# A change to a kernel

A Trainium2 kernel in raw Bass. Each change is traced through the code before it is run; then its result is given, and at the end why.

## The inputs

From the reference program:

~~~python
D_MODEL = 1024
BATCH = 1
SEQ = 1024
DEPTH = 1
DEC_BATCH = 8
DEC_SEQ = 8
PAST_LEN = 1024
PAGE_SIZE = 128
M_HEADS = 4
M_DQK = 128
M_DV = D_MODEL // M_HEADS
M_CHUNK = 64
A_HEADS = 16
A_KV = 4
A_HD = D_MODEL // A_HEADS
A_GROUP = A_HEADS // A_KV
WINDOW = 128
WIN_CACHE = min(WINDOW, PAST_LEN)
D_FF = 4 * D_MODEL
EPS = 1e-6
F_BIAS = 3.0
_SIZES = (M_HEADS * M_DQK, M_HEADS * M_DQK, M_HEADS * M_DV, M_HEADS * M_DV, M_HEADS, M_HEADS,
          A_HEADS * A_HD, A_KV * A_HD, A_KV * A_HD, D_MODEL, D_MODEL)
D_IN = 2 * M_HEADS * M_DQK + 2 * M_HEADS * M_DV + 2 * M_HEADS + A_HEADS * A_HD + 2 * A_KV * A_HD + 2 * D_MODEL
kernel_name = 'hybrid_mlstm_swa_sink_decoder_step'
_drawn_inputs = setup_inputs
def setup_inputs(seed: int = 0) -> dict:
    key = jax.random.key(seed)
    ks = jax.random.split(key, 20)
    nrm = lambda k, shape, scale: jax.random.normal(k, shape, jnp.float32) * scale
    b_i = nrm(ks[9], (DEPTH, M_HEADS), 0.1)
    b_f = F_BIAS + nrm(ks[10], (DEPTH, M_HEADS), 0.5)
    return {
        'x_prompt': nrm(ks[0], (BATCH, SEQ, D_MODEL), 1.0),
        'x_sample': nrm(ks[1], (DEC_BATCH, DEC_SEQ, D_MODEL), 1.0),
        'state_C': nrm(ks[2], (DEPTH, DEC_BATCH, M_HEADS, M_DQK, M_DV), 0.3),
        'state_n': nrm(ks[3], (DEPTH, DEC_BATCH, M_HEADS, M_DQK), 1.0),
        'state_m': jax.random.uniform(ks[4], (DEPTH, DEC_BATCH, M_HEADS), jnp.float32, -1.0, 1.0),
        'cache_k': nrm(ks[5], (DEPTH, DEC_BATCH, WIN_CACHE, A_KV, A_HD), 1.0),
        'cache_v': nrm(ks[6], (DEPTH, DEC_BATCH, WIN_CACHE, A_KV, A_HD), 1.0),
        'norm_attn': 1.0 + nrm(ks[7], (DEPTH, D_MODEL), 0.02),
        'w_in': nrm(ks[8], (DEPTH, D_MODEL, D_IN), D_MODEL ** -0.5),
        'b_gate': jnp.concatenate([b_i, b_f], axis=-1),
        'mlstm_norm': 1.0 + nrm(ks[11], (DEPTH, M_HEADS * M_DV), 0.02),
        'sinks': nrm(ks[12], (DEPTH, A_HEADS), 0.5),
        'w_out': nrm(ks[13], (DEPTH, D_MODEL, D_MODEL), D_MODEL ** -0.5),
        'norm_mlp': 1.0 + nrm(ks[14], (DEPTH, D_MODEL), 0.02),
        'w_up': nrm(ks[15], (DEPTH, D_MODEL, D_FF), D_MODEL ** -0.5),
        'w_down': nrm(ks[16], (DEPTH, D_FF, D_MODEL), D_FF ** -0.5),
        'norm_final': 1.0 + nrm(ks[17], (D_MODEL,), 0.02),
    }
def setup_inputs(seed=0):
    import zlib
    import numpy as np
    out = dict(_drawn_inputs(seed))
    spreads = {}
    factors = {'mlstm_norm': 21.572, 'sinks': 200.0, 'norm_mlp': 9.047, 'norm_final': 23.528}
    for name, (base, spread) in spreads.items():
        noise = np.random.default_rng([zlib.crc32(name.encode()), seed]).standard_normal(out[name].shape)
        drawn = base * np.exp(spread * noise) if base else spread * noise
        out[name] = __import__('jax').numpy.asarray(drawn.astype(out[name].dtype))
    for name, factor in factors.items():
        out[name] = (out[name] * factor).astype(out[name].dtype)
    return out
~~~

## The kernel

This version passes the check below. Parts that the changes do not touch are left out, as marked.

~~~python
from contextlib import ExitStack
import concourse.bass as bass
# ... lines 3 to 8 stand in the diff
D = 1024
SEQ = 1024
NSEQ = 8
DSEQ = 8
T = SEQ + NSEQ * DSEQ
NT = (T + P - 1) // P
KT = D // P
MH = 4
# ... lines 17 to 19 left out
HD = 64
NKV = 4
GRP = 4
# ... lines 23 to 25 left out
BIG = 1e30
C_MQ = 0
C_MK = C_MQ + MH * DK
C_MV = C_MK + MH * DK
C_MO = C_MV + MH * DV
C_GATE = C_MO + MH * DV
C_AQ = C_GATE + 2 * MH
C_AK = C_AQ + D
C_AV = C_AK + NKV * HD
C_GA = C_AV + NKV * HD
C_GB = C_GA + D
WCOLS = 256
BLK = KT * (WCOLS + 8)
CHUNKS = [(0, 384), (384, 384), (768, 320)]
QK_SCALE = float(DK) ** -0.5
ATT_SCALE = float(HD) ** -0.5
NG = FF // WCOLS
def rows_of(i):
    return P if i < NT - 1 else T - P * (NT - 1)
# ... lines 45 to 52 left out
BLOCKS = block_list()
NPROJ = len(BLOCKS) - 4
# ... lines 55 to 57 left out
FIRST_UNIT = [sum(n_units(x) for x in range(b)) for b in range(NPROJ + 1)]
PROJ_UNITS = FIRST_UNIT[NPROJ]
OUT_UNITS = 4 * NT
B_MLP = len(BLOCKS)
RING = 3
# ... lines 63 to 73 left out
def spread(units, slots):
    n, out, at = sum(slots), [], 0
    for k in range(len(slots)):
        upto = -(-len(units) * sum(slots[:k + 1]) // n)
        out.append(units[at:upto])
        at = upto
# ... lines 80 to 86 left out
def ml_fills(units, first):
    parts = spread(units, [first] + [n for x in SLOTS for n in x])
    out, at = [], 1
# ... lines 90 to 99 left out
def samples_before(s):
    p, x = divmod(s, NT)
    return p + (x > SAMPLE_AT)
def pairs_in(x):
    return {SAMPLE_AT: (0, 1)}.get(x, (x - SAMPLE_AT + 1,) if x > SAMPLE_AT else ())
PAIRS = NSEQ
def pairs_before(s):
    p, x = divmod(s, NT)
    return p * PAIRS + sum(len(pairs_in(y)) for y in range(x))
# ... lines 109 to 114 stand in the diff
        for _u in range(n_units(_b)):
            GATES[_b, _u] = len(GATES)
def layer_kernel(nc, x_prompt, x_sample, state_C, state_n, state_m, cache_k, cache_v, norm_attn, w_in, b_gate,
                 mlstm_norm, sinks, w_out, norm_mlp, w_up, w_down, norm_final,
# ... lines 119 to 132 left out
    with ctx:
# ... lines 134 to 138 left out
        def sem(name):
            return ctx.enter_context(nc.semaphore(name))
        bank = [ctx.enter_context(nc.psum_tensor(f"bank{n}", [P, 512], F32)) for n in range(8)]
        ident = sb("ident", [P, P])
# ... lines 143 to 155 left out
        sink_b = sb("sink_b", [P, 16])
# ... lines 157 to 164 left out
        with s:
# ... lines 166 to 182 left out
            with ExitStack() as s2:
                a2 = scope_alloc(s2)
# ... lines 185 to 194 left out
            row_f = a("row_f", [MH, T])
            row_t = a("row_t", [MH, T])
            row_b = a("row_b", [MH, T])
            row_m = a("row_m", [MH, T])
            row_x = a("row_x", [MH, T])
            row_r = a("row_r", [MH, T])
            q4 = a("q4", [P, T])
        vaug = (vaug0, vaug1)
        with ExitStack() as s:
# ... lines 204 to 216 stand in the diff
                a2 = scope_alloc(s2)
                kc = a2("kc", [P, 2, NKV * HD])
                vc = a2("vc", [P, 2, NKV * HD])
                kcT = a2("kcT", [P, 2, 2, P])
                sprob = a2("sprob", [P, 2, 192])
                spT = a2("spT", [P, 2, P])
                o2 = a2("o2", [P, P])
                qsmp = a2("qsmp", [P, 2, NSEQ, GRP, DSEQ])
# ... lines 225 to 241 left out
        consts = sem("consts")
# ... lines 243 to 249 left out
        free_a = sem("free_a")
# ... lines 251 to 290 left out
        cin_out = [sem(f"cin_out{n}") for n in range(2)]
        pc_out = sem("pc_out")
        at_s = sem("at_s")
        at_m = sem("at_m")
# ... lines 295 to 300 stand in the diff
        at_o = sem("at_o")
        kc_in = [sem(f"kc_in{n}") for n in range(2)]
        vc_in = [sem(f"vc_in{n}") for n in range(2)]
        mask_made = sem("mask_made")
# ... lines 305 to 353 left out
        def cols(i):
            return slice(i * P, i * P + rows_of(i))
        def done_before(b):
            if b < NPROJ:
                return gemm_a, FIRST_UNIT[b + 1]
            return gemm_v, NT * (b - NPROJ + 1)
        S_PER = NT
        AQ_BLOCKS = (12, 14)
        GB_BLOCKS = (24, 25)
        def out_ring(m):
# ... lines 364 to 369 stand in the diff
        @block.sync
        def _(sp):
            def load_block(b):
                kind = BLOCKS[b][0]
                if b >= 2:
                    sp.wait_ge(*done_before(b - 2))
                r = raw[:, b % 2, 0:KT * WCOLS].rearrange("p (k c) -> p k c", k=KT)
# ... lines 377 to 381 left out
                elif kind in ("v", "mk", "mq", "av", "ak"):
                    c0 = {"v": C_MV, "mk": C_MK, "mq": C_MQ, "av": C_AV, "ak": C_AK}[kind]
                    c0 += WCOLS * (BLOCKS[b][1] if len(BLOCKS[b]) > 1 else 0)
                    sp.dma_start(r, w_in_k[:, :, c0:c0 + WCOLS]).then_inc(raw_in[b % 2], 16)
                elif kind == "out":
                    cq = BLOCKS[b][1]
                    src = w_out[0].rearrange("(p h g c) n -> h p c g n", p=2, h=2, g=GRP)
                    for h in range(2):
                        for p in range(2):
                            sp.dma_start(r[64 * h:64 * h + 64, GRP * p:GRP * p + GRP, :],
                                         src[h, p, :, :, cq * WCOLS:(cq + 1) * WCOLS]).then_inc(raw_in[b % 2], 16)
                else:
                    c0 = {"aq": C_AQ, "mo": C_MO, "ga": C_GA, "gb": C_GB}[kind]
                    _, p, gg = BLOCKS[b]
                    for h in range(2):
                        for g in range(2):
                            at = c0 + (2 * p + h) * 256 + (2 * gg + g) * HD
                            sp.dma_start(r[:, :, (2 * g + h) * HD:(2 * g + h + 1) * HD],
                                         w_in_k[:, :, at:at + HD]).then_inc(raw_in[b % 2], 16)
            def small(dst, src):
                sp.dma_start(dst, src, allow_slow_non_contiguous=True).then_inc(const_in, 16)
# ... lines 403 to 440 left out
            def load_bc(s):
# ... lines 442 to 445 left out
                for q in range(2):
                    sp.dma_start(bc[:, s % 2, 2 * q:2 * q + 2, 0:rows_of(i)],
                                 gate_rows[q, 2 * p:2 * p + 2, cols(i)].unsqueeze(0)
                                 .broadcast_to([P, 2, rows_of(i)])).then_inc(bc_in[s % 2], 16)
# ... lines 450 to 505 left out
            def sampled(fills):
# ... lines 507 to 530 left out
                sp.dma_start(p_v[0, 0].rearrange("t h d -> t (h d)"), avn[:, NT - 2, :]).then_inc(out_dma, 16)
                for s in range(NSEQ):
                    at = slice(s * DSEQ, (s + 1) * DSEQ)
                    sp.dma_start(s_k[0, s, WIN - DSEQ:].rearrange("t h d -> t (h d)"),
                                 kout[at, 1, :]).then_inc(out_dma, 16)
                    sp.dma_start(s_v[0, s, WIN - DSEQ:].rearrange("t h d -> t (h d)"),
                                 avn[at, NT - 1, :]).then_inc(out_dma, 16)
# ... lines 538 to 556 left out
            def up_dma(g, slot):
                sp.dma_start(raw[:, slot, 0:KT * WCOLS].rearrange("p (k c) -> p k c", k=KT),
                             w_up_k[:, :, bass.ds(g * WCOLS, WCOLS)]).then_inc(raw_in[slot], 16)
# ... lines 560 to 566 left out
            sp.wait_ge(gemm_a, PROJ_UNITS + UP_UNITS)
            dn_dma(0)
            with sp.Fori(2, NG) as g:
                sp.wait_ge(gemm_a, g * UP_UNITS + PROJ_UNITS)
# ... lines 571 to 575 left out
            sp.wait_ge(gemm_a, PROJ_UNITS + UP_UNITS * NG)
# ... lines 577 to 588 left out
        def _(pe):
            def tr(out, in_, rows):
                return nc.tensor.transpose(out, in_, ident[0:rows, 0:rows])
            def norm_transposes(t, src):
# ... lines 593 to 595 left out
                for h in range(2):
# ... lines 597 to 599 left out
                    for k in range(4):
                        last = tr(bank[4 + n % 4][:, k * P:k * P + rows],
                                  src[0:rows, i % 2, (4 * h + k) * P:(4 * h + k + 1) * P], rows)
                    last.then_inc(norm_tp, 1)
# ... lines 604 to 611 stand in the diff
                    (w, x), k = PASSES[step // KT], step % KT
                    if u == 0 and step == 2 * KT:
# ... lines 614 to 626 stand in the diff
                pe.wait_ge(free_a, NT)
                def part(b, at, tiles, c):
                    for x, i in enumerate(tiles):
                        last = tr(bank[b][0:MH, at + x * P:at + x * P + rows_of(i)],
                                  gnat[0:rows_of(i), i, c:c + MH], rows_of(i))
                    return last
                pe.wait_ge(norm_lo, 2 * NT)
                part(4, 0, range(0, 4), 0).then_inc(gate_tp, 1)
                part(5, 0, range(4, 8), 0).then_inc(gate_tp, 1)
                part(6, 0, [8], 0)
                part(6, 64, [8], MH).then_inc(gate_tp, 1)
                part(7, 0, range(0, 4), MH).then_inc(gate_tp, 1)
                pe.wait_ge(gate_ev, 1)
                part(4, 0, range(4, 8), MH).then_inc(gate_tp, 1)
# ... lines 641 to 726 left out
            def mlstm(p):
                pe.wait_ge(free_a, FIRST_UNIT[4 * p + 4])
# ... lines 729 to 735 left out
                for x in range(NT):
# ... lines 737 to 749 left out
                        ml_pair(s, pairs[1])
                        fill(slots[x][2])
                    if x + 1 < NT:
                        ml_scores(s + 1)
# ... lines 754 to 780 stand in the diff
                if pair == NB:
# ... lines 782 to 797 stand in the diff
                pe.wait_ge(kc_in[b % 2], 16 * (b // 2 + 1))
                if b >= 1:
                    pe.wait_ge(sk_e, b)
                for p in range(2):
                    last = tr(bank[3][:, p * P:(p + 1) * P], kc[:, b % 2, p * P:(p + 1) * P], P)
                last.then_inc(sk_t, 1)
            def ss_scores(b):
# ... lines 805 to 807 left out
                    pe.wait_ge(ss_m, b)
                for kv in range(NKV):
                    p, half = divmod(kv, 2)
                    at = slice(64 * half, 64 * half + 64)
# ... lines 812 to 818 stand in the diff
                if b >= 1:
                    pe.wait_ge(ss_te, b)
                tr(bank[5][:, 0:P], sprob[:, b % 2, 0:P], P)
                tr(bank[5][0:64, P:2 * P], sprob[:, b % 2, P:192], P).then_inc(ss_t, 1)
            def ss_values(b):
# ... lines 824 to 828 left out
                nc.tensor.matmul(bank[6][:, 0:256], spT[0:64, 1, :], avn[0:64, NT - 1, :], start=False,
                                 stop=True).then_inc(ss_v, 1)
            def ss_outputs(b):
                pe.wait_ge(ss_o2, b + 1)
                if b >= 1:
# ... lines 834 to 849 stand in the diff
                        fill(fills[n + 1])
                        at_transposes(u)
                    if n % 2:
# ... lines 853 to 862 stand in the diff
                pe.wait_ge(at_o, NB)
                ss_keys(0)
                ss_scores(0)
                pe.wait_ge(ko_e, 2)
# ... lines 867 to 878 left out
            def attention():
                pe.wait_ge(ml_te, 2 * S_PER)
                pe.wait_ge(ml_sc, 2 * PAIRS)
                pe.wait_ge(consts, 4)
# ... lines 883 to 888 left out
            pe.wait_ge(consts, 1)
# ... lines 890 to 923 left out
            def up_unit(g, u, slot, hslot):
                tile, (c0, cn) = u // 3, CHUNKS[u % 3]
                n = hslot * UP_UNITS + u
                pe.wait_ge(free_a, g * UP_UNITS + (PROJ_UNITS + u - 3))
# ... lines 928 to 939 left out
            def down(g, wait_b, slot, hslot):
                pe.wait_ge(w_lo_done, wait_b)
                pe.wait_ge(lo_done, g * UP_UNITS + UP_UNITS)
                for n, i in enumerate(DN_ORDER):
                    if i == NT - 1:
                        passes, at = ((w_hi, hid_hi), (w_lo, hid_hi)), slice(SEQ, SEQ + P)
                    else:
                        passes, at = ((w_hi, hid_hi), (w_hi, hid_lo), (w_lo, hid_hi)), cols(i)
# ... lines 948 to 983 left out
        def _(act):
            chain = [0]
            def link(ins):
                chain[0] += 1
                ins.then_inc(act_chain, 1)
                act.wait_ge(act_chain, chain[0])
            def split(b, half=None):
                act.wait_ge(raw_in[b % 2], RAW_AT[b])
                at = part_cols(b, half)
                nc.scalar.activation(w_hi[:, b % 2, at], raw[:, b % 2, at], ACT.Copy)\
                    .then_inc(w_hi_half if half == 0 else w_hi_done, 1)
            def square(t, src, to):
# ... lines 996 to 998 left out
                ins = nc.scalar.activation(to[0:rows, :], src, ACT.Square,
                                           accum_out=stat[0:rows, t // NT, t % NT:t % NT + 1])
                ins.then_inc(norm_sq, 1)
            def round_x(t):
                i = t % NT
                for h in range(2):
                    n = 2 * t + h
                    act.wait_ge(norm_tp, n + 1)
                    if t >= NT and h == 0:
                        act.wait_ge(gemm_v, 3 * NT + i + 1)
                    nc.scalar.activation(xT_hi[:, 4 * h:4 * h + 4, cols(i)], half_view(4 + n % 4, rows_of(i)),
                                         ACT.Copy).then_inc(norm_hi, 1)
# ... lines 1011 to 1017 stand in the diff
                    off = 8 if b == 0 else 0
                    if b == 0:
                        nc.scalar.activation(gnat[0:r, u, :], src[0:r, 0:8], ACT.Copy)
                    if b == 4 and u == 0:
# ... lines 1022 to 1024 left out
                    nc.scalar.activation(dst, src[0:r, off:off + DV], ACT.Copy).then_inc(free_a, 1)
                elif kind == "av":
# ... lines 1027 to 1030 left out
                    nc.scalar.activation(avn[0:r, u, :], src[0:r, 0:WCOLS], ACT.Copy).then_inc(free_a, 1)
                elif kind == "ak":
                    tile, (c0, cn) = u // 3, CHUNKS[u % 3]
                    if u == 0:
                        act.wait_ge(cin_out[0], 64)
# ... lines 1036 to 1045 stand in the diff
                        j = BLOCKS[b][1] * GRP + 2 * BLOCKS[b][2] + tile
                        dst = aqT[:, j, c0:c0 + cn]
                    else:
                        dst = (mk if kind == "mk" else mq)(BLOCKS[b][1], tile, slice(c0, c0 + cn))
                    nc.scalar.activation(dst, src[:, 0:cn], ACT.Copy,
                                         scale=QK_SCALE if kind == "mq" else 1.0).then_inc(free_a, 1)
                else:
                    c0, cn = CHUNKS[u % 3]
# ... lines 1054 to 1056 left out
                    nc.scalar.activation(sig[:, m % 2, 0:cn], src[:, 0:cn], ACT.Tanh, scale=0.5).then_inc(free_a, 1)
            def gate_rows_act():
                act.wait_ge(const_in, 16 * 9)
                def row(dst, at, n, b, c, bias, wait):
                    act.wait_ge(gate_tp, wait)
                    return nc.scalar.activation(dst[:, at:at + n], bank[b][0:MH, c:c + n], ACT.Identity,
                                                bias=bias[:, :])
# ... lines 1064 to 1072 left out
                nc.scalar.activation(row_t[:, :], row_t[:, :], ACT.Ln, bias=1.0).then_inc(gate_ln, 1)
            def gate_exps():
                act.wait_ge(gate_arg, 1)
                nc.scalar.activation(row_t[:, :], row_t[:, :], ACT.Exp).then_inc(gate_exp, 1)
                nc.scalar.activation(q4[64:64 + MH, :], row_m[:, :], ACT.Exp, scale=-1.0).then_inc(gate_exp, 1)
                nc.scalar.activation(q4[96:96 + MH, :], row_i[:, :], ACT.Exp).then_inc(gate_exp, 1)
            def ml_weights(s):
                n = rows_of(tile_of_step(s))
                act.wait_ge(ml_wa, s + 1)
                nc.scalar.activation(wgt[0:n, s % 2, :, 0:n], wgt[0:n, s % 2, :, 0:n], ACT.Exp).then_inc(ml_we, 1)
            def ml_keys(s):
# ... lines 1084 to 1092 left out
                for hh in range(2):
                    ins = nc.scalar.activation(kw[0:n, s % 2, hh, :], bank[4][0:n, hh * P:(hh + 1) * P], ACT.Copy,
                                               scale=nat[0:n, i, 3, 2 * p + hh:2 * p + hh + 1])
                ins.then_inc(ml_kw, 1)
            def ml_second(s):
# ... lines 1098 to 1105 left out
                nc.scalar.activation(hh_b[0:n, s % 2, :, 0, :], by_group(bank[6][0:n, 0:DV]), ACT.Copy,
                                     scale=small[0:n, s % 2, 2:3]).then_inc(ml_h0, 1)
                for hh in range(2):
# ... lines 1109 to 1111 left out
                    ins = nc.scalar.activation(by_group(hjunk[0:n, :]), hh_b[0:n, s % 2, :, hh, :], ACT.Square,
                                               accum_out=small[0:n, s % 2, 4 + hh:5 + hh])
# ... lines 1114 to 1125 left out
            def mlstm_act(p):
# ... lines 1127 to 1131 left out
                for x in range(NT):
# ... lines 1133 to 1140 left out
                    if x == SAMPLE_AT:
                        fill(slots[x][2])
                    if x + 1 < NT:
                        ml_keys(s + 1)
# ... lines 1145 to 1165 stand in the diff
                nc.scalar.activation(aqT[:, p * GRP:(p + 1) * GRP, cols(i)], half_view(7, P), ACT.Copy).then_inc(at_o, 1)
            def ss_keys(b):
                act.wait_ge(sk_t, b + 1)
                if b >= 2:
                    act.wait_ge(ss_s, b - 1)
                nc.scalar.activation(kcT[:, b % 2, :, :], bank[3][:, 0:256].rearrange("c (p w) -> c p w", p=2),
                                     ACT.Copy).then_inc(sk_e, 1)
            def ss_exps(b):
                act.wait_ge(ss_m, b + 1)
                nc.scalar.activation(sst[:, b % 2, 3:4], sst[:, b % 2, 3:4], ACT.Exp)
                nc.scalar.activation(sprob[:, b % 2, :], sprob[:, b % 2, :], ACT.Exp, bias=sst[:, b % 2, 2:3],
                                     scale=ATT_SCALE, accum_out=sst[:, b % 2, 4:5]).then_inc(ss_e, 1)
            def ss_pT(b):
# ... lines 1179 to 1182 left out
                nc.scalar.activation(spT[0:64, 1, :], bank[5][0:64, P:2 * P], ACT.Copy).then_inc(ss_te, 1)
            def ss_out(b):
                act.wait_ge(ss_ot, b + 1)
                for half in range(2):
                    at = slice(64 * half, 64 * half + 64)
                    src = bank[7][at, 0:P].rearrange("c (p h r) -> c p h r", p=2, h=2)[:, :, half, :]
                    dst = aqT[at, :, SEQ + b * DSEQ:SEQ + (b + 1) * DSEQ]
                    for p in range(2):
                        ins = nc.scalar.activation(dst[:, p * GRP:(p + 1) * GRP, :],
                                                   src[:, p, :].rearrange("c (g t) -> c g t", g=GRP), ACT.Copy)
                ins.then_inc(ss_o, 1)
# ... lines 1194 to 1205 stand in the diff
                        at_prev(u)
                    if n % 2:
                        at_out(u // 2)
            def sampled_act(fills):
                act.wait_ge(ko_t, 2)
                nc.scalar.activation(kout[:, 0, :], bank[5][:, 0:256], ACT.Copy).then_inc(ko_e, 1)
                nc.scalar.activation(kout[0:64, 1, :], bank[6][0:64, 0:256], ACT.Copy).then_inc(ko_e, 1)
# ... lines 1213 to 1255 left out
            act.wait_ge(gemm_a, PROJ_UNITS)
            for i in range(NT):
# ... lines 1258 to 1261 left out
                nc.scalar.activation(xT_hi[:, :, cols(i)], hT[:, :, cols(i)], ACT.Copy).then_inc(mg_hi, 1)
# ... lines 1263 to 1265 left out
            def split_mlp(raw_n, slot):
                act.wait_ge(raw_in[slot], raw_n)
                n = KT * WCOLS
                nc.scalar.activation(w_hi[:, slot, 0:n], raw[:, slot, 0:n], ACT.Copy).then_inc(w_hi_done, 1)
# ... lines 1270 to 1278 left out
            def read_up(g, hslot, raw_n, slot):
                for u in range(UP_UNITS):
                    tile, (c0, cn) = u // 3, CHUNKS[u % 3]
                    n = hslot * UP_UNITS + u
                    act.wait_ge(gemm_a, g * UP_UNITS + (PROJ_UNITS + u + 1))
# ... lines 1284 to 1309 left out
        def _(dve):
            chain = [0]
            def link(ins):
                chain[0] += 1
                ins.then_inc(dve_chain, 1)
                dve.wait_ge(dve_chain, chain[0])
            def split(b, half=None):
# ... lines 1317 to 1320 left out
                at = part_cols(b, half)
                ins = nc.vector.tensor_tensor(w_lo[:, b % 2, at], raw[:, b % 2, at], w_hi[:, b % 2, at].bitcast(F32),
# ... lines 1323 to 1346 left out
            def gate_scans():
# ... lines 1348 to 1352 left out
                for b in range(NSEQ):
                    at = slice(SEQ + b * DSEQ, SEQ + (b + 1) * DSEQ)
# ... lines 1355 to 1379 left out
            def gate_columns():
                dve.wait_ge(gate_q4, 3)
                for b, i0, k, r in ((4, 0, 4, P), (5, 4, 4, P), (6, 8, 1, 64)):
                    for q in range(4):
                        if q != 1:
                            src = bank[b][0:r, 0:k * P].rearrange("t (i q h) -> t i q h", q=4, h=32)[:, :, q, 0:MH]
                            ins = nc.vector.tensor_copy(nat[0:r, i0:i0 + k, q, :], src)
                ins.then_inc(gate_nat, 1)
            def ml_exponents(s):
# ... lines 1389 to 1397 left out
                for hh in range(2):
                    ins = nc.vector.scalar_tensor_tensor(wgt[0:n, s % 2, hh, 0:n], bc[0:n, s % 2, hh, 0:n],
# ... lines 1400 to 1402 left out
            def ml_weigh(s):
# ... lines 1404 to 1407 left out
                nc.vector.tensor_tensor(w, bank[5][0:n, 0:256].rearrange("s (h t) -> s h t", h=2)[:, :, 0:n], w,
                                        ALU.mult).then_inc(ml_sw, 1)
# ... lines 1410 to 1416 left out
            def sampled_states(p, g):
                hh, j = divmod(g, 4)
                dve.wait_ge(ml_su, PAIRS * p + g + 1)
                for half in range(2):
                    b = 4 * half + j
                    v = Cin[:, hh, b, :]
                    ins = nc.vector.scalar_tensor_tensor(v, v, dec[:, 2 * p + hh, 8 + b:9 + b], bank[4 + half][:, 0:VA],
                                                         ALU.mult, ALU.add)
                ins.then_inc(ml_sc, 1)
            def ml_second(s):
# ... lines 1427 to 1434 left out
                nc.vector.tensor_scalar(hh_b[0:n, s % 2, :, 1, :], by_group(bank[7][0:n, 0:DV]), small[0:n, s % 2, 3:4], None,
                                        ALU.mult).then_inc(ml_h1, 1)
                if i < NT - 1:
# ... lines 1438 to 1443 left out
                    for hh in range(2):
                        if i == 0:
                            ins = nc.vector.tensor_copy(Cst[:, p, hh, :], bank[4 + hh][:, 0:VA])
                        else:
                            ins = nc.vector.scalar_tensor_tensor(Cst[:, p, hh, :], Cst[:, p, hh, :],
# ... lines 1449 to 1457 left out
            def mlstm_dve(p):
# ... lines 1459 to 1463 left out
                for x in range(NT):
# ... lines 1465 to 1474 left out
                    if x == SAMPLE_AT:
                        sampled_states(p, pairs[1])
                        fill(slots[x][2])
                    if x + 1 < NT:
# ... lines 1479 to 1521 stand in the diff
                    dve.wait_ge(mask_io, 16 * 17)
                if b >= 2:
                    dve.wait_ge(ss_t, b - 1)
                st = sst[:, b % 2]
                own = WIN + DSEQ * (NSEQ - 1 - b)
                for x, lo, hi, m in ((0, 0, WIN, 0), (5, WIN, WIN + 64, own)):
                    ins = nc.vector.tensor_tensor_reduce(out=sprob[:, b % 2, lo:hi], in0=bank[4][:, lo:hi],
                                                         in1=smask[:, m:m + hi - lo], scale=1.0, scalar=-BIG,
# ... lines 1530 to 1534 left out
                nc.vector.tensor_tensor(st[:, 3:4], sink_s[:, :], st[:, 1:2], ALU.subtract).then_inc(ss_m, 1)
            def ss_divide(b):
                dve.wait_ge(ss_e, b + 1)
                st = sst[:, b % 2]
# ... lines 1539 to 1541 left out
                nc.vector.tensor_scalar(v, v, st[:, 5:6], None, ALU.mult).then_inc(ss_p, 1)
            def ss_gather(b):
# ... lines 1544 to 1546 left out
                if b == 0:
                    link(nc.vector.memset(o2[:, :], 0.0))
                for kv in range(NKV):
                    at = slice(32 * kv, 32 * kv + 32)
                    half = kv % 2
                    ins = nc.vector.tensor_copy(o2[at, 64 * half:64 * half + 64], bank[6][at, kv * HD:(kv + 1) * HD])
                ins.then_inc(ss_o2, 1)
# ... lines 1554 to 1569 stand in the diff
                fill(fills[0])
                dve.wait_ge(free_a, FIRST_UNIT[17])
                dve.wait_ge(at_v, NB)
                for p in range(2):
                    ins = nc.vector.tensor_copy(qsmp[:, p, :, :, :].rearrange("c b g t -> c g b t"),
                                                aqT[:, p * GRP:(p + 1) * GRP, SEQ:T]
                                                .rearrange("c g (b t) -> c g b t", t=DSEQ))
# ... lines 1577 to 1586 left out
            def gated(b, u):
                kind, p, gg = BLOCKS[b]
# ... lines 1589 to 1591 left out
                dve.wait_ge(free_a, FIRST_UNIT[b] + u + 1)
                h = hT[:, j, c0:c0 + cn]
                g = sig[:, m % 2, 0:cn]
                if kind == "mo":
                    link(nc.vector.tensor_scalar(g, g, 1.0, mnorm[:, j:j + 1], ALU.add, ALU.mult))
                    nc.vector.tensor_tensor(h, h, g, ALU.mult).then_inc(sg_use, 1)
                elif kind == "ga":
                    dve.wait_ge(sg_use, m - 5)
                    nc.vector.scalar_tensor_tensor(h, g, 1.0, h, ALU.add, ALU.mult).then_inc(sg_use, 1)
                else:
# ... lines 1602 to 1606 left out
                    nc.vector.scalar_tensor_tensor(h, a, 0.5, h, ALU.mult, ALU.add).then_inc(sg_use, 1)
# ... lines 1608 to 1634 left out
            for i in range(NT):
# ... lines 1636 to 1638 left out
                nc.vector.tensor_tensor(xT_lo[:, :, cols(i)], hT[:, :, cols(i)], xT_hi[:, :, cols(i)].bitcast(F32),
                                        ALU.subtract).then_inc(mg_lo, 1)
            def split_mlp(count, slot):
                dve.wait_ge(w_hi_done, count)
                n = KT * WCOLS
                nc.vector.tensor_tensor(w_lo[:, slot, 0:n], raw[:, slot, 0:n], w_hi[:, slot, 0:n].bitcast(F32),
                                        ALU.subtract).then_inc(w_lo_done, 1)
# ... lines 1646 to 1671 left out
            def hidden(g, hslot, count, slot):
                for u in range(UP_UNITS):
# ... lines 1674 to 1680 left out
                    ins = nc.vector.tensor_tensor(hid_lo[:, hslot, tile, c0:c0 + n], sqr[:, u % 2, 0:n],
                                                  hid_hi[:, hslot, tile, c0:c0 + n].bitcast(F32), ALU.subtract)
                    if n < cn:
                        ins = nc.vector.tensor_tensor(hid_hi[:, hslot, tile, T:T + NS], sqr[:, u % 2, n:cn],
# ... lines 1685 to 1731 left out
        def _(pool):
            chain = [0]
            def link(ins):
                chain[0] += 1
                ins.then_inc(pool_chain, 1)
                pool.wait_ge(pool_chain, chain[0])
            def keep_where(t, pattern, base, ch, op, fill):
                return nc.gpsimd.affine_select(out=t, in_=t, compare_op=op, fill=fill, base=base, pattern=pattern,
                                               channel_multiplier=ch)
# ... lines 1741 to 1764 left out
            nc.gpsimd.memset(q4[:, :], 0.0).then_inc(consts, 1)
            link(nc.gpsimd.memset(row_r[:, :], 1.0))
            nc.gpsimd.memset(row_r[:, 0:SEQ:P], 0.0)
            nc.gpsimd.memset(row_r[:, SEQ:T:DSEQ], 0.0).then_inc(consts, 1)
            def ml_query(s):
# ... lines 1770 to 1772 left out
                if i == 0:
                    pool.wait_ge(free_a, FIRST_UNIT[4 * p + 4])
                if s >= 2:
                    pool.wait_ge(ml_n, s - 1)
                if i < NT - 1:
                    nc.gpsimd.tensor_tensor(qs[:, s % 2, :, 0:n], hT[:, p * GRP:p * GRP + 2, cols(i)], bc[:, s % 2, 2:4, 0:n],
                                            ALU.mult).then_inc(ml_qs, 1)
                    return
                for hh in range(2):
                    dst = qz[:, hh, :, :].rearrange("c a (j x) -> c a j x", x=40)[:, :, :, 0:DSEQ]
                    ins = nc.gpsimd.tensor_tensor(dst, mq(p, hh, cols(i)).rearrange("c (a j t) -> c a j t", a=2, t=DSEQ),
# ... lines 1784 to 1786 left out
            def ml_keys(s):
# ... lines 1788 to 1792 left out
                for hh in range(2):
                    ins = nc.gpsimd.tensor_tensor(kwz[:, hh, :, :],
# ... lines 1795 to 1821 left out
            pool.wait_ge(ml_t, 2 * S_PER)
            link(nc.gpsimd.memset(smask[0:DSEQ, :], 0.0))
            keep_where(smask[0:DSEQ, 0:WIN], [[1, WIN]], -1, -1, ALU.is_ge, -BIG)
            new = smask[0:DSEQ, WIN:MASKW]
# ... lines 1826 to 1836 stand in the diff
        "mlstm_norm", "sinks", "w_out", "norm_mlp", "w_up", "w_down", "norm_final"]
_OUTS = [(1, SEQ, D), (NSEQ, DSEQ, D), (1, 1, MH, DK, DV), (1, 1, MH, DK), (1, 1, MH),
         (1, 1, WIN, NKV, HD), (1, 1, WIN, NKV, HD), (1, NSEQ, MH, DK, DV), (1, NSEQ, MH, DK), (1, NSEQ, MH),
         (1, NSEQ, WIN, NKV, HD), (1, NSEQ, WIN, NKV, HD)]
def kernel(**inputs):
# ... lines 1842 to 1847 left out
    for name in _INS:
        a = _np.ascontiguousarray(inputs[name])
        arrays[f"in_{name}"] = a
        args.append(nc.dram_tensor(f"in_{name}", a.shape, _mybir.dt.from_np(a.dtype), kind="ExternalInput").ap())
    for i, shape in enumerate(_OUTS):
        args.append(nc.dram_tensor(f"out_{i}", shape, _mybir.dt.float32, kind="ExternalOutput").ap())
# ... lines 1854 to 1856 left out
~~~

## The check

Each version is built for the chip and then run in the instruction-level simulator with its race detector on. The run must end, and the outputs must be finite and agree with the reference within bounds. A version can fail by a data race, a semaphore race, a deadlock, NaN or inf, wrong values, a read of memory that it has not written, or a refusal by the build. The simulator fills memory that was never written with NaN and refuses most reads of bytes that still belong to an earlier tile.

## Change 1, to the kernel above

~~~diff
--- before.py
+++ after.py
@@ -3,6 +3,7 @@
 from concourse import mybir
 F32 = mybir.dt.float32
 F32R = mybir.dt.float32r
+I32 = mybir.dt.int32
 ALU = mybir.AluOpType
 ACT = mybir.ActivationFunctionType
 P = 128
@@ -109,6 +110,15 @@
 HALF = 2 * NB
 FILL_ATT = spread(units_of(15, 23), W_P0 + W_SS + W_P1)
 FILL_P0, FILL_SS, FILL_P1 = FILL_ATT[:HALF + 1], FILL_ATT[HALF + 1:-HALF - 1], FILL_ATT[-HALF - 1:]
+ATT_FIRST = FIRST_UNIT[15]
+ATT_UNITS = [sum(len(x) for x in y) for y in (FILL_P0, FILL_SS, FILL_P1)]
+BANK_OF, BANK_BEFORE, _used = [], [], {}
+for _n in range(PROJ_UNITS):
+    _at = _n - ATT_FIRST
+    in_prompt = 0 <= _at < ATT_UNITS[0] or ATT_UNITS[0] + ATT_UNITS[1] <= _at < sum(ATT_UNITS)
+    BANK_OF.append(_n % 2 if in_prompt else _n % RING)
+    BANK_BEFORE.append(_used.get(BANK_OF[_n]))
+    _used[BANK_OF[_n]] = _n
 GATES = {}
 for _b in range(NPROJ):
     if BLOCKS[_b][0] in ("mo", "ga", "gb"):
@@ -204,13 +214,14 @@
             a = scope_alloc(s)
             a("under_hT", [P, KT, T])
             avn = a("avn", [P, NT, NKV * HD])
-            akz = a("akz", [P, NKV, T])
+            akT = a("akT", [P, 2, T])
             aqT = a("aqT", [P, KT, T])
             amask = a("amask", [P, 2 * P])
+            nbig = a("nbig", [P, 1])
             smask = a("smask", [P, MASKW])
             with ExitStack() as s2:
                 a2 = scope_alloc(s2)
-                prob = a2("prob", [P, 2, GRP, 2 * P])
+                prob = a2("prob", [P, 2, GRP, P])
                 pT = a2("pT", [P, 2, 2, GRP * P])
                 ast = a2("ast", [P, 2, 6, GRP])
             with ExitStack() as s2:
@@ -295,6 +306,7 @@
         at_e = sem("at_e")
         at_p = sem("at_p")
         at_t = sem("at_t")
+        at_pc = sem("at_pc")
         at_p0 = sem("at_p0")
         at_p1 = sem("at_p1")
         at_v = sem("at_v")
@@ -364,6 +376,10 @@
             return 8 if m < 3 * NT else 4
         def at_unit(u):
             return u % (2 * NB) // 2, u // (2 * NB), u % 2
+        def score_bank(u, half):
+            return bank[2 + 2 * (u % 2) + half]
+        def prevs_before(u):
+            return prev_count(u) - 1 if at_unit(u)[0] else u // HALF * (HALF - 2)
         def prev_count(u):
             return u + 1 - 2 * (at_unit(u)[1] + 1)
         block = ctx.enter_context(nc.Block())
@@ -604,8 +620,8 @@
             PASSES = ((w_hi, xT_hi), (w_hi, xT_lo), (w_lo, xT_hi))
             def proj_unit(b, u):
                 n = FIRST_UNIT[b] + u
-                if n >= RING:
-                    pe.wait_ge(free_a, n - RING + 1)
+                if BANK_BEFORE[n] is not None:
+                    pe.wait_ge(free_a, BANK_BEFORE[n] + 1)
                 if u == 0:
                     pe.wait_ge(w_hi_done, b + 1)
                 for step in range(3 * KT):
@@ -614,13 +630,13 @@
                         pe.wait_ge(w_lo_done, b + 1)
                     if BLOCKS[b][0] in NATURAL:
                         rhs = w_view(w, b, k)
-                        out = bank[n % RING][0:rows_of(u), 0:WCOLS + 8 if b == 0 else WCOLS]
+                        out = bank[BANK_OF[n]][0:rows_of(u), 0:WCOLS + 8 if b == 0 else WCOLS]
                         lhsT = x[:, k, cols(u)]
                     else:
                         tile, (c0, cn) = u // 3, CHUNKS[u % 3]
                         lhsT = w_stat(w, b, k, tile)
                         rhs = x[:, k, c0:c0 + cn]
-                        out = bank[n % RING][:, 0:cn]
+                        out = bank[BANK_OF[n]][:, 0:cn]
                     last = nc.tensor.matmul(out, lhsT, rhs, start=(step == 0), stop=(step == 3 * KT - 1))
                 last.then_inc(gemm_a, 1)
             def gate_transposes():
@@ -754,27 +770,25 @@
                         fill(slots[x][-1])
                 ml_transposes(s0 + NT - 1)
             def at_scores(u):
-                i, p, half = at_unit(u)
-                kv = 2 * p + half
+                i, p, gg = at_unit(u)
                 lo = 0 if i else P
-                if u >= 1:
-                    pe.wait_ge(at_m, u)
-                for g in range(GRP):
-                    out = bank[3 + g // 2][:, (g % 2) * 256 + lo:(g % 2) * 256 + 256]
-                    last = nc.tensor.matmul(out, aqT[:, p * GRP + g, cols(i)],
-                                            akz[:, kv, (i - 1) * P + lo:(i + 1) * P], start=True, stop=True)
+                if u >= 2:
+                    pe.wait_ge(at_e, u - 1)
+                for g in range(2):
+                    for half in range(2):
+                        at = slice(64 * half, 64 * half + 64)
+                        out = score_bank(u, half)[:, g * 256 + lo:g * 256 + 256]
+                        last = nc.tensor.matmul(out, aqT[at, p * GRP + 2 * gg + g, cols(i)],
+                                                akT[at, p, (i - 1) * P + lo:(i + 1) * P], start=True, stop=True)
                 last.then_inc(at_s, 1)
             def at_transposes(u):
-                i, p, half = at_unit(u)
                 pe.wait_ge(at_p, u + 1)
-                if i and prev_count(u) > 1:
-                    pe.wait_ge(at_p0, prev_count(u) - 1)
                 if u >= 1:
                     pe.wait_ge(at_p1, u)
-                for kb in range(2 if i else 1):
-                    kb = kb if i else 1
-                    for g in range(GRP):
-                        last = tr(bank[5 + kb][:, g * P:(g + 1) * P], prob[:, u % 2, g, kb * P:(kb + 1) * P], P)
+                if prevs_before(u):
+                    pe.wait_ge(at_pc, prevs_before(u))
+                for x in range(GRP):
+                    last = tr(bank[6][:, x * P:(x + 1) * P], prob[:, u % 2, x, :], P)
                 last.then_inc(at_t, 1)
             def at_values(pair):
                 i, p, _ = at_unit(2 * pair)
@@ -782,16 +796,18 @@
                     pe.wait_ge(ss_o, NSEQ)
                 elif pair:
                     pe.wait_ge(at_o, pair)
-                for half in range(2):
-                    u, kv = 2 * pair + half, 2 * p + half
-                    for kb in range(2):
-                        if kb:
-                            pe.wait_ge(at_p1, u + 1)
-                        elif i:
-                            pe.wait_ge(at_p0, prev_count(u))
-                        if kb or i:
-                            last = nc.tensor.matmul(bank[7][64 * half:64 * half + 64, :],
-                                                    avn[:, i - 1 + kb, kv * HD:(kv + 1) * HD], pT[:, half, kb, :],
+                u = 2 * pair + 1
+                for kb in range(2):
+                    if kb:
+                        pe.wait_ge(at_p1, u + 1)
+                    elif i:
+                        pe.wait_ge(at_p0, prev_count(u))
+                    if kb or i:
+                        for half in range(2):
+                            kv = 2 * p + half
+                            out = bank[7][64 * half:64 * half + 64, :].rearrange("d (a c) -> d a c", a=2)
+                            last = nc.tensor.matmul(out, avn[:, i - 1 + kb, kv * HD:(kv + 1) * HD],
+                                                    pT[:, :, kb, 256 * half:256 * half + 256],
                                                     start=(kb == 0 or i == 0), stop=(kb == 1))
                 last.then_inc(at_v, 1)
             def ss_keys(b):
@@ -812,7 +828,7 @@
                     q = qsmp[at, p, b, :, :].rearrange("c g t -> c (g t)")
                     out = bank[4][32 * kv:32 * kv + 32, :]
                     nc.tensor.matmul(out[:, 0:P], q, kcT[at, b % 2, p, :], start=True, stop=True)
-                    last = nc.tensor.matmul(out[:, P:192], q, akz[at, kv, SEQ:T], start=True, stop=True)
+                    last = nc.tensor.matmul(out[:, P:192], q, akT[at, p, SEQ:T], start=True, stop=True)
                 last.then_inc(ss_s, 1)
             def ss_transposes(b):
                 pe.wait_ge(ss_p, b + 1)
@@ -834,16 +850,17 @@
                     pe.wait_ge(ss_o, b)
                 tr(bank[7][:, 0:P], o2[:, :], P).then_inc(ss_ot, 1)
             def prompt(p, fills):
-                pe.wait_ge(free_a, FIRST_UNIT[15 + 2 * p])
+                pe.wait_ge(free_a, ATT_FIRST + (ATT_UNITS[0] + ATT_UNITS[1] if p else 0))
                 if p:
                     pe.wait_ge(ss_te, NSEQ)
                 u0 = p * HALF
                 at_scores(u0)
+                at_scores(u0 + 1)
                 fill(fills[0])
                 for n in range(HALF):
                     u = u0 + n
-                    if n + 1 < HALF:
-                        at_scores(u + 1)
+                    if n + 2 < HALF:
+                        at_scores(u + 2)
                         at_transposes(u)
                         fill(fills[n + 1])
                     else:
@@ -853,10 +870,8 @@
                         at_values(u // 2)
             def sampled(fills):
                 for x, i in enumerate((NT - 2, NT - 1)):
-                    for kv in range(NKV):
-                        p, half = divmod(kv, 2)
-                        last = nc.tensor.matmul(bank[5 + x][0:rows_of(i), p * P:(p + 1) * P], akz[:, kv, cols(i)],
-                                                ident[:, :], start=(half == 0), stop=(half == 1))
+                    for p in range(2):
+                        last = tr(bank[5 + x][0:rows_of(i), p * P:(p + 1) * P], akT[:, p, cols(i)], P)
                     last.then_inc(ko_t, 1)
                 fill(fills[0])
                 pe.wait_ge(free_a, FIRST_UNIT[17])
@@ -1011,7 +1026,7 @@
             def read_unit(b, u):
                 kind = BLOCKS[b][0]
                 n = FIRST_UNIT[b] + u
-                src = bank[n % RING]
+                src = bank[BANK_OF[n]]
                 act.wait_ge(gemm_a, n + 1)
                 if kind == "v":
                     r = rows_of(u)
@@ -1036,10 +1051,7 @@
                         act.wait_ge(cin_out[1], 64)
                         act.wait_ge(pc_out, 64)
                         act.wait_ge(ml_t, 2 * S_PER)
-                    for half in range(2):
-                        at = slice(64 * half, 64 * half + 64)
-                        ins = nc.scalar.activation(akz[at, 2 * tile + half, c0:c0 + cn], src[at, 0:cn], ACT.Copy)
-                    ins.then_inc(free_a, 1)
+                    nc.scalar.activation(akT[:, tile, c0:c0 + cn], src[:, 0:cn], ACT.Copy).then_inc(free_a, 1)
                 elif kind in ("mk", "mq", "aq"):
                     tile, (c0, cn) = u // 3, CHUNKS[u % 3]
                     if kind == "aq":
@@ -1145,21 +1157,22 @@
                         fill(slots[x][-1])
                 ml_third(s0 + NT - 1)
             def at_exps(u):
-                i = at_unit(u)[0]
-                lo = 0 if i else P
                 act.wait_ge(at_m, u + 1)
+                if u >= 2:
+                    act.wait_ge(at_t, u - 1)
                 nc.scalar.activation(ast[:, u % 2, 3, :], ast[:, u % 2, 3, :], ACT.Exp)
-                for g in range(GRP):
-                    v = prob[:, u % 2, g, lo:]
-                    ins = nc.scalar.activation(v, v, ACT.Exp, bias=ast[:, u % 2, 2, g:g + 1], scale=ATT_SCALE,
-                                               accum_out=ast[:, u % 2, 4, g:g + 1])
+                for x in range(GRP):
+                    g = x % 2
+                    ins = nc.scalar.activation(prob[:, u % 2, x, :], score_bank(u, x // 2)[:, g * 256 + P:g * 256 + 256],
+                                               ACT.Exp, bias=ast[:, u % 2, 2, x:x + 1], scale=ATT_SCALE,
+                                               accum_out=ast[:, u % 2, 4, x:x + 1])
                 ins.then_inc(at_e, 1)
             def at_prev(u):
                 if at_unit(u)[0] == 0:
                     return
                 act.wait_ge(at_t, u + 1)
                 act.wait_ge(at_v, u // 2)
-                nc.scalar.activation(pT[:, u % 2, 0, :], bank[5][:, :], ACT.Copy).then_inc(at_p0, 1)
+                nc.scalar.activation(pT[:, u % 2, 0, :], bank[6][:, :], ACT.Copy).then_inc(at_pc, 1)
             def at_out(pair):
                 i, p, _ = at_unit(2 * pair)
                 act.wait_ge(at_v, pair + 1)
@@ -1194,12 +1207,13 @@
             def prompt_act(p, fills):
                 u0 = p * HALF
                 at_exps(u0)
+                at_exps(u0 + 1)
                 fill(fills[0])
                 for n in range(HALF):
                     u = u0 + n
-                    if n + 1 < HALF:
+                    if n + 2 < HALF:
                         at_prev(u)
-                        at_exps(u + 1)
+                        at_exps(u + 2)
                         fill(fills[n + 1])
                     else:
                         fill(fills[n + 1])
@@ -1479,43 +1493,47 @@
                         ml_weigh(s + 1)
                         fill(slots[x][-1])
             def at_mask(u):
-                i, p, half = at_unit(u)
-                kv = 2 * p + half
-                lo = 0 if i else P
+                i, p, gg = at_unit(u)
                 dve.wait_ge(at_s, u + 1)
                 if u == 0:
                     dve.wait_ge(consts, 5)
                 if u == HALF:
                     dve.wait_ge(ss_v, NSEQ)
                     dve.wait_ge(ss_ot, NSEQ)
-                if u >= 2:
-                    dve.wait_ge(at_t, u - 1)
                 st = ast[:, u % 2]
-                for g in range(GRP):
-                    src = bank[3 + g // 2][:, (g % 2) * 256 + lo:(g % 2) * 256 + 256]
-                    ins = nc.vector.tensor_tensor_reduce(out=prob[:, u % 2, g, lo:], in0=src, in1=amask[:, lo:],
-                                                         scale=1.0, scalar=-BIG, op0=ALU.add, op1=ALU.max,
-                                                         accum_out=st[:, 0, g:g + 1])
+                later = amask[:, 0:P].bitcast(I32).unsqueeze(1).broadcast_to([P, 2, P])
+                def part(half, kb):
+                    return score_bank(u, half)[:, :].rearrange("q (g b k) -> q g b k", g=2, b=2)[:, :, kb, :]
+                for half in range(2):
+                    prev = part(half, 0) if i else nbig[:, :].unsqueeze(2).broadcast_to([P, 2, P])
+                    ins = nc.vector.copy_predicated(part(half, 1), later, prev)
                 link(ins)
-                sk = sink_b[:, kv * GRP:(kv + 1) * GRP]
-                link(nc.vector.scalar_tensor_tensor(st[:, 1, :], st[:, 0, :], ATT_SCALE, sk, ALU.mult, ALU.max))
+                for half in range(2):
+                    ins = nc.vector.tensor_reduce(st[:, 0, 2 * half:2 * half + 2], part(half, 1), mybir.AxisListType.X,
+                                                  ALU.max)
+                link(ins)
+                sk = sink_b[:, :].rearrange("t (v g) -> t v g", g=GRP)[:, 2 * p:2 * p + 2, 2 * gg:2 * gg + 2]
+                def by_half(x):
+                    return st[:, x, :].rearrange("t (v g) -> t v g", g=2)
+                link(nc.vector.scalar_tensor_tensor(by_half(1), by_half(0), ATT_SCALE, sk, ALU.mult, ALU.max))
                 nc.vector.tensor_scalar(st[:, 2, :], st[:, 1, :], -1.0, None, ALU.mult)
-                nc.vector.tensor_tensor(st[:, 3, :], sk, st[:, 1, :], ALU.subtract).then_inc(at_m, 1)
+                nc.vector.tensor_tensor(by_half(3), sk, by_half(1), ALU.subtract).then_inc(at_m, 1)
             def at_divide(u):
-                lo = 0 if at_unit(u)[0] else P
                 dve.wait_ge(at_e, u + 1)
                 st = ast[:, u % 2]
                 link(nc.vector.tensor_tensor(st[:, 5, :], st[:, 4, :], st[:, 3, :], ALU.add))
                 link(nc.vector.reciprocal(st[:, 5, :], st[:, 5, :]))
-                for g in range(GRP):
-                    v = prob[:, u % 2, g, lo:]
-                    ins = nc.vector.tensor_scalar(v, v, st[:, 5, g:g + 1], None, ALU.mult)
-                ins.then_inc(at_p, 1)
+                v = prob[:, u % 2, :, :]
+                nc.vector.tensor_tensor(v, v, st[:, 5, :].unsqueeze(2).broadcast_to([P, GRP, P]),
+                                        ALU.mult).then_inc(at_p, 1)
             def at_own(u):
                 dve.wait_ge(at_t, u + 1)
                 if u >= 2:
                     dve.wait_ge(at_v, u // 2)
-                nc.vector.tensor_copy(pT[:, u % 2, 1, :], bank[6][:, :]).then_inc(at_p1, 1)
+                nc.vector.tensor_tensor(pT[:, u % 2, 1, :].rearrange("k (x q) -> k x q", x=GRP),
+                                        bank[6][:, :].rearrange("k (x q) -> k x q", x=GRP),
+                                        amask[:, P:2 * P].unsqueeze(1).broadcast_to([P, GRP, P]),
+                                        ALU.mult).then_inc(at_p1, 1)
             def ss_mask(b):
                 dve.wait_ge(ss_s, b + 1)
                 if b == 0:
@@ -1554,16 +1572,19 @@
             def prompt_dve(p, fills):
                 u0 = p * HALF
                 at_mask(u0)
+                at_mask(u0 + 1)
                 at_divide(u0)
                 fill(fills[0])
                 for n in range(HALF):
                     u = u0 + n
-                    if n + 1 < HALF:
-                        at_mask(u + 1)
+                    if n + 2 < HALF:
+                        at_mask(u + 2)
                         at_own(u)
                         at_divide(u + 1)
                         fill(fills[n + 1])
                     else:
+                        if n + 1 < HALF:
+                            at_divide(u + 1)
                         fill(fills[n + 1])
                         at_own(u)
             def sampled_dve(fills):
@@ -1826,11 +1847,17 @@
             own = DSEQ * (NSEQ - 1)
             link(keep_where(new, [[-1, MASKW - WIN]], own, 1, ALU.is_ge, -BIG))
             keep_where(new, [[1, MASKW - WIN]], -own, 0, ALU.is_ge, -BIG).then_inc(mask_made, 1)
-            for kv in range(NKV):
-                link(nc.gpsimd.memset(akz[64 * (1 - kv % 2):64 * (1 - kv % 2) + 64, kv, :], 0.0))
-            link(nc.gpsimd.memset(amask[:, :], 0.0))
-            keep_where(amask[:, 0:P], [[1, P]], -1, -1, ALU.is_ge, -BIG).then_inc(consts, 1)
-            keep_where(amask[:, P:2 * P], [[-1, P]], 0, 1, ALU.is_ge, -BIG).then_inc(consts, 1)
+            nc.gpsimd.memset(nbig[:, :], -BIG)
+            link(nc.gpsimd.memset(amask[:, :], 1.0))
+            keep_where(amask[:, 0:P], [[1, P]], -1, -1, ALU.is_ge, 0.0).then_inc(consts, 1)
+            keep_where(amask[:, P:2 * P], [[1, P]], 0, -1, ALU.is_ge, 0.0).then_inc(consts, 1)
+            for u in range(2 * HALF):
+                if at_unit(u)[0] == 0:
+                    continue
+                pool.wait_ge(at_pc, prev_count(u))
+                v = pT[:, u % 2, 0, :]
+                nc.gpsimd.affine_select(out=v, in_=v, compare_op=ALU.is_ge, fill=0.0, base=-1,
+                                        pattern=[[0, GRP], [-1, P]], channel_multiplier=1).then_inc(at_p0, 1)
             for t in range(NT, 3 * NT):
                 rms(t)
 _INS = ["x_prompt", "x_sample", "state_C", "state_n", "state_m", "cache_k", "cache_v", "norm_attn", "w_in", "b_gate",
~~~

### Trace

1. The diff, hunk by hunk.
   - `I32` is a dtype name.
   - `ATT_FIRST`, `ATT_UNITS`, `BANK_OF` and `BANK_BEFORE` give each projection unit a bank: n%2 inside the prompt phases, n%RING elsewhere.
   - `akz` [P,4,T] becomes `akT` [P,2,T]. `nbig` is added, and `prob` halves.
   - Semaphore `at_pc`, `score_bank` (banks 2,3 or 4,5) and `prevs_before` are added.
   - PE: `proj_unit`, `at_scores`, `at_transposes` (bank 6 only), `at_values`, `ss_scores`, `prompt` (two units ahead) and the `ko_t` transposes.
   - ACT: `read_unit`, the `ak` store, `at_exps`, `at_prev`, `prompt_act`.
   - DVE: `at_mask` with `copy_predicated`, `at_divide`, `at_own`, `prompt_dve`.
   - Pool: the `akz` memsets go, `amask` becomes 0/1, and a loop cuts `pT[:, u % 2, 0, :]` and raises `at_p0`.

2. Bank ring. Can a projection unit overwrite an unread bank? `pe.wait_ge(free_a, BANK_BEFORE[n] + 1)` names the last unit in that bank, and ACT reads units in index order. Does score bank 2 meet a unit's data? At p=0 the wait is `ATT_FIRST`, so every earlier unit has been read. At p=1 it adds `ATT_UNITS[0] + ATT_UNITS[1]`, so all sampled units have been read. In the other direction, the first sampled unit in bank 2 follows `at_transposes(15)`. That waits `at_p` 16, hence `at_divide(15)` and `at_e` 16, so bank 2's last exps (u=14) are over. Closed.

3. Scores. HALF is 16. Units 0, 2, … use banks 2,3; units 1, 3, … use banks 4,5. The two halves contract over partitions 0-63 and 64-127, which are different row tiles. The Trainium skill's PSUM page forbids two row tiles in one bank at once; `score_bank(u, half)` gives each half its own bank. The two g column ranges of one bank both have `start=True`, but neither accumulates later, so cleared bits do no harm. `at_scores(u)` waits `at_e` u-1, so exps of u-2 are complete, and DVE's work on that bank came before them through `at_m`.

4. Entry to the phases. For u=0 and 1, `attention` waits `ml_te` 2*S_PER and `ml_sc` 2*PAIRS. For u=16 and 17, `ss_te` NSEQ covers bank 5's last read, and `ss_e`, `ss_m` (for bank 4) and the key evacuations of bank 3 stand before it in the chain. Bank 6 at u=16 waits for `at_p`, which DVE raises after its own gather from bank 6.

5. Mask meaning. `amask[:, 0:P]` keeps 1 where k-q-1>=0, i.e. k>q. Own keys with k>q are future keys; previous-block keys with k>q lie within the 128 window. So replacing own by previous score there leaves exactly 128 valid scores. For i=0 `nbig` supplies -BIG, and 0.125·(-1e30) exponentiates to a finite 0. `amask[:, P:]` keeps q-k>=0 with k on partitions: own keys. Pool's base -1, pattern [0],[-1], multiplier 1 keeps k-q-1>=0: previous keys. The split is exact.

6. Legality of `copy_predicated`: output in PSUM of 4-byte type, mask in SBUF viewed as int32 (1.0 is non-zero), data `part(half, 0)` in PSUM. That is one PSUM tensor input, the limit on the PSUM page. `at_own` has one PSUM input and `amask` from SBUF. Pool touches only `pT` in SBUF. Its pattern counts 4·128=512, matching `v`; whether the builder also wants equal rank is not shown.

7. Index order. x=2·half+g. Exps read `score_bank(u, x//2)` at g*256+P. `sk` slices v=2p..2p+1 and g=2gg..2gg+1, and `by_half` has the same order. `at_values` takes columns 256*half of both gg slots; output column is (gg,g,q), head group 2gg+g, which `half_view(7, P)` stores. `kb` now encloses `half`: starts on partitions 0-63 and 64-127 clear different quadrants, so neither clears the other's partial sum.

8. `prevs_before`: u=2 gives 0, u=3 gives 1, u=15 gives 13, u=16 gives 14, u=18 gives 14. `prev_count(18)` is 15, so the numbering continues. Before rewriting bank 6, PE waits `at_p1` u for DVE's read and `at_pc` for ACT's. Pool waits `at_pc` prev_count(u), and `at_values` waits `at_p0`. `at_prev` rewrites a `pT` slot only after `at_v` u//2. Closed.

9. Deadlock by hand.
   - Start: PE scores 0, 1; DVE mask 0, 1, divide 0; ACT exps 0, 1.
   - n=0: PE scores 2 (`at_e` 1), transposes 0 (`at_p` 1). ACT exps 2 needs `at_m` 3 and `at_t` 1. DVE mask 2, own 0, divide 1.
   - n=3: transposes 3 needs `at_pc` 1 from ACT's n=2, and values 1 needs `at_p0` 2, which follows ACT's prev(3).
   - n=14: DVE divides 15 before `fills[15]`. n=15: transposes 15 needs `at_pc` 13, from prev(14).
   - A fill's unit n waits for the last unit in its bank, which ACT reads in the same or an earlier fill, whose conditions PE has already met.

   No cycle appears.

10. Reuse of `prob` and `ast`. Exps u+2 wait `at_t` u+1, so transposes u have read `prob`. `at_mask(u+2)` follows `at_divide(u)` on DVE, and ACT's statistics were consumed through `at_e`. Closed.

11. Bank 6 readers. `at_prev` (ACT) and `at_own` (DVE) both wait `at_t` u+1 and read bank 6. Does anything separate them? No; formerly they read banks 5 and 6. The PSUM page reports that ScalarE read beside VectorE read on one bank and quadrant does collide on the chip. Both are reads, so no value depends on their order; whether the simulator's detector counts two reads as a conflict is not shown. This stays open.

12. First writers and addresses. `akT` is written whole by ACT with `src[:, 0:cn]`, tile = p, partitions 64·half+d. `ss_scores` reads the same halves, and the `ko_t` transposes give [rows,128] for each p. `nbig` precedes linked Pool work and the two `consts` increments; DVE waits `consts` 5. The count of increments is unchanged. Space falls by 8704 bytes for the keys and 4096 for `prob`. `aqT`, `amask` and `smask` move lower, over earlier scopes; the mLSTM layout is left out, while the `ak` waits on `cin_out`, `pc_out`, `ml_t` and Pool's `ml_t` wait remain.

13. Weighing. No wrong value, uninitialised read or cycle is found. The riskiest new access is the shared read of bank 6: its rewrite is closed by `pe.wait_ge(at_pc, prevs_before(u))` and the `at_p1` wait, but the two reads stay concurrent. Should the detector count read against read, the failure would be a bank conflict. The moved addresses are a smaller possible race. The forecast is a pass with that reserve.

Verdict before the run: it passes the check (chance of passing: 66 in 100).

### Result

The version failed with a data race.

~~~text
PsumBankConflict: PSUM bank conflict (core 0): DVE READ(bank6) and the earlier Activation READ(bank6) both use PSUM bank 6, partitions 0-31, and nothing orders them: the earlier instruction is Activation instruction #372 and engine DVE is only synchronized with Activation instructions through #370.
Prior Instruction I-9189 : ACT Activation wait:S[at_v]>=1 out=[dt.float32@pT_set:[[2048, 128], [1, 512]]] in=[dt.float32@bank6_set:[[512, 128], [1, 512]], 0, 1, 0] func=ActivationFunctionType.Copy  update:S[at_pc]++1
Current Instruction I-10873 : DVE TensorTensor wait:S[at_v]>=1 out=[dt.float32@pT_set+512:[[2048, 128], [1, 512]]] in=[dt.float32@bank6_set:[[512, 128], [1, 512]], dt.float32@amask_set+128:[[256, 128], [0, 4], [1, 128]]] op=AluOpType.mult  update:S[at_p1]++1
~~~

## Trying a fix

Step 11 found this fault: DVE's `TensorTensor` I-10873 in `at_own` and Activation's I-9189 in `at_prev` share bank 6, and DVE knows Activation only through #370, not #372. A repair can order the two reads; `at_pc` already marks the end of Activation's.

~~~diff
--- before.py
+++ after.py
@@ -1529,4 +1529,6 @@
             def at_own(u):
                 dve.wait_ge(at_t, u + 1)
+                if at_unit(u)[0]:
+                    dve.wait_ge(at_pc, prev_count(u))
                 if u >= 2:
                     dve.wait_ge(at_v, u // 2)
~~~

DVE now reads bank 6 after Activation's copy of the same unit; the next copy stands behind `at_p1` and the next transposes, so an `at_pc` increment cannot overtake the wait. `at_prev(u)` needs nothing that DVE issues after `at_own(u)`, in the last two units either, so no cycle is expected. The remaining risk is a fault this one hid: lowered SBUF addresses, Pool's in-place cut or the second prompt phase. A pass is more likely than not. Chance of passing: 79 in 100.

The patched version passed the check.

The run confirms that ordering DVE's read of bank 6 after Activation's clears the conflict and that no deadlock or second fault follows; the patched version was not run on a chip. The patch cures the fault: for each unit with a previous block the two reads can no longer overlap. The opposite order, `at_prev` waiting for `at_p1` u+1, is another place to mend; no run tested it.

## Why change 1 failed

The deciding rule stands in the Trainium skill's PSUM page: two engines on one bank and quadrant need an order, reads against reads included. Before the change `at_prev` read `bank[5]` while `at_own` read `bank[6]`, so the two copies could run side by side.

A chip would be harmed when the reads overlap: that page reports ScalarE-read with VectorE-read raising `PSUM_COLLISION`, status 1004, with wrong data. This kernel was not run on a chip.

The trace in hindsight. Step 11 stood on the fault and stopped short: "whether the simulator's detector counts two reads as a conflict is not shown. This stays open." That "no value depends on their order" was treated as a defence, although the page says colliding reads mostly return wrong data. The check names a data race but no bank conflict, and the result files this PSUM bank conflict under it.

Step 13 did name the shared read of bank 6 the riskiest access. With the pair unordered and the rule stated, it should have forecast a failure instead of a pass with a reserve.

The patched version keeps the bank ring, the mask, Pool's cut and the moved addresses, and it passed. The reserve of step 13 about a race at those addresses was not borne out.

To carry over. When a change merges two PSUM banks into one, list every engine that reads or writes the merged bank and find what orders each pair of accesses by two different engines to the same quadrant, be it one semaphore or a chain of them. Two reads of one bank and quadrant need that order too.
